# Expert value rows with a second copy of V, narrower and more numerous gather slots, and re-timed sample-token DMAs on the sync queue

A Trainium2 kernel in raw Bass, reviewed for correctness before it was run.

## The reference

~~~python
import math
import jax, jax.numpy as jnp
from jax import lax
import numpy as np
D_MODEL = 1024
BATCH = 1
SEQ = 512
DEPTH = 1
DEC_BATCH = 8
DEC_SEQ = 1
PAST_LEN = 4096
PAGE_SIZE = 128
H_A = 4
DK_A = 128
DV_A = 128
CONV_W = 4
H_B = 4
DK_B = 128
DV_B = 256
ROPE_BASE = 10000.0
CHUNK = 64
N_KEYS = 128
N_EXPERTS = N_KEYS * N_KEYS
PEER_HEADS = 8
PEER_DQ = 256
PEER_TOPK = 16
PEER_BLOCK = 128
EPS = 1e-6
QA = H_A * DK_A
VA = H_A * DV_A
QB = H_B * DK_B
VB = H_B * DV_B
CONV_CH = 2 * QA + VA
IN_SIZES = (CONV_CH, VA, H_A, H_A, QB, QB, VB, VB, D_MODEL, D_MODEL)
IN_DIM = CONV_CH + VA + 2 * H_A + 2 * QB + 2 * VB + 2 * D_MODEL
kernel_name = "hybrid_deltanet_retention_peer_step"
def rmsnorm(x, g):
    xf = x.astype(jnp.float32)
    y = xf * lax.rsqrt(jnp.mean(xf * xf, axis=-1, keepdims=True) + EPS)
    return (y * g.astype(jnp.float32)).astype(x.dtype)
def l2norm(x):
    xf = x.astype(jnp.float32)
    return xf * lax.rsqrt(jnp.sum(xf * xf, axis=-1, keepdims=True) + EPS)
def split_cols(t, sizes):
    out, o = [], 0
    for s in sizes:
        out.append(t[..., o:o + s])
        o += s
    return out
def chunk_len(L):
    return CHUNK if L % CHUNK == 0 else L
def to_chunks(t, C):
    B, L = t.shape[0], t.shape[1]
    return t.reshape((B, L // C, C) + t.shape[2:]).swapaxes(2, 3)
def from_chunks(o):
    B, N, H, C, D = o.shape
    return o.swapaxes(2, 3).reshape(B, N * C, H, D)
def causal_conv(x, buf, w):
    L = x.shape[1]
    xp = jnp.concatenate([buf.astype(x.dtype), x], axis=1)
    out = xp[:, 0:L] * w[0]
    for i in range(1, CONV_W):
        out = out + xp[:, i:i + L] * w[i]
    return jax.nn.silu(out), xp[:, -(CONV_W - 1):]
def rope(x, pos):
    half = x.shape[-1] // 2
    inv = ROPE_BASE ** (-jnp.arange(half, dtype=jnp.float32) / half)
    ang = pos[:, None] * inv[None, :]
    cos = jnp.cos(ang)[None, :, None, :]
    sin = jnp.sin(ang)[None, :, None, :]
    x1, x2 = x[..., :half], x[..., half:]
    return jnp.concatenate([x1 * cos - x2 * sin, x2 * cos + x1 * sin], axis=-1)
def gated_delta(q, k, v, beta, logd, S0):
    f32 = jnp.float32
    C = chunk_len(q.shape[1])
    q, k, v = (to_chunks(t.astype(f32), C) for t in (q, k, v))
    beta, logd = to_chunks(beta, C), to_chunks(logd, C)
    G = jnp.cumsum(logd, axis=-1)
    tril = jnp.tril(jnp.ones((C, C), bool))
    strict = jnp.tril(jnp.ones((C, C), bool), -1)
    decay_in = jnp.exp(jnp.where(tril, G[..., :, None] - G[..., None, :], -jnp.inf))
    kb = k * beta[..., None]
    Lmat = jnp.where(strict, jnp.einsum('bnhid,bnhjd->bnhij', kb, k) * decay_in, 0.0)
    eye = jnp.eye(C, dtype=f32)
    T = lax.linalg.triangular_solve(Lmat + eye, jnp.broadcast_to(eye, Lmat.shape),
                                    left_side=True, lower=True, unit_diagonal=True)
    u = jnp.einsum('bnhij,bnhje->bnhie', T, v * beta[..., None])
    w = jnp.einsum('bnhij,bnhjd->bnhid', T, kb * jnp.exp(G)[..., None])
    qk = jnp.einsum('bnhid,bnhjd->bnhij', q, k) * decay_in
    qg = q * jnp.exp(G)[..., None]
    kd = k * jnp.exp(G[..., -1:] - G)[..., None]
    gC = jnp.exp(G[..., -1])
    def step(S, xs):
        u_c, w_c, qk_c, qg_c, kd_c, g_c = xs
        v_new = u_c - jnp.einsum('bhcd,bhde->bhce', w_c, S)
        o = jnp.einsum('bhcd,bhde->bhce', qg_c, S) + jnp.einsum('bhij,bhje->bhie', qk_c, v_new)
        S = S * g_c[..., None, None] + jnp.einsum('bhcd,bhce->bhde', kd_c, v_new)
        return S, o
    xs = tuple(jnp.moveaxis(t, 1, 0) for t in (u, w, qk, qg, kd, gC))
    S, o = lax.scan(step, S0.astype(f32), xs)
    return from_chunks(jnp.moveaxis(o, 0, 1)), S
def retention(q, k, v, S0):
    f32 = jnp.float32
    C = chunk_len(q.shape[1])
    q, k, v = (to_chunks(t.astype(f32), C) for t in (q, k, v))
    logg = jnp.log1p(-(2.0 ** (-5.0 - jnp.arange(H_B, dtype=f32))))
    idx = jnp.arange(C, dtype=f32)
    tril = jnp.tril(jnp.ones((C, C), bool))
    D = jnp.exp(jnp.where(tril[None], (idx[:, None] - idx[None, :])[None] * logg[:, None, None], -jnp.inf))
    q_dec = jnp.exp((idx[None, :] + 1.0) * logg[:, None])
    k_dec = jnp.exp((C - 1.0 - idx[None, :]) * logg[:, None])
    gC = jnp.exp(C * logg)
    inner = jnp.einsum('bnhij,bnhje->bnhie', jnp.einsum('bnhid,bnhjd->bnhij', q, k) * D, v)
    qd = q * q_dec[:, :, None]
    kd = k * k_dec[:, :, None]
    def step(S, xs):
        inner_c, qd_c, kd_c, v_c = xs
        o = inner_c + jnp.einsum('bhcd,bhde->bhce', qd_c, S)
        S = S * gC[:, None, None] + jnp.einsum('bhcd,bhce->bhde', kd_c, v_c)
        return S, o
    xs = tuple(jnp.moveaxis(t, 1, 0) for t in (inner, qd, kd, v))
    S, o = lax.scan(step, S0.astype(f32), xs)
    return from_chunks(jnp.moveaxis(o, 0, 1)), S
def token_mixers(xn, conv_buf, s_delta, s_ret, pos, w_in, conv_w, a_log, dt_bias,
                 gn_a, gn_b, w_br_a, w_br_b, w_out):
    f32 = jnp.float32
    B, L, _ = xn.shape
    proj = jnp.einsum('bld,de->ble', xn, w_in)
    qkv_a, gate_a, b_a, a_a, q_b, k_b, v_b, gate_b, sel_a, sel_b = split_cols(proj, IN_SIZES)
    qkv_a, conv_new = causal_conv(qkv_a, conv_buf, conv_w)
    q_a, k_a, v_a = split_cols(qkv_a, (QA, QA, VA))
    q_a = l2norm(q_a.reshape(B, L, H_A, DK_A)) * (DK_A ** -0.5)
    k_a = l2norm(k_a.reshape(B, L, H_A, DK_A))
    v_a = v_a.reshape(B, L, H_A, DV_A)
    beta = jax.nn.sigmoid(b_a.astype(f32))
    logd = -jnp.exp(a_log.astype(f32)) * jax.nn.softplus(a_a.astype(f32) + dt_bias.astype(f32))
    o_a, s_delta_new = gated_delta(q_a, k_a, v_a, beta, logd, s_delta)
    o_a = rmsnorm(o_a, gn_a) * jax.nn.silu(gate_a.reshape(B, L, H_A, DV_A).astype(f32))
    o_a = o_a.reshape(B, L, VA).astype(xn.dtype)
    q_b = rope(q_b.reshape(B, L, H_B, DK_B).astype(f32), pos)
    k_b = rope(k_b.reshape(B, L, H_B, DK_B).astype(f32), pos) * (DK_B ** -0.5)
    v_b = v_b.reshape(B, L, H_B, DV_B)
    o_b, s_ret_new = retention(q_b, k_b, v_b, s_ret)
    o_b = rmsnorm(o_b, gn_b) * jax.nn.silu(gate_b.reshape(B, L, H_B, DV_B).astype(f32))
    o_b = o_b.reshape(B, L, VB).astype(xn.dtype)
    merged = (jax.nn.sigmoid(sel_a) * jnp.einsum('blv,vd->bld', o_a, w_br_a)
              + jax.nn.sigmoid(sel_b) * jnp.einsum('blv,vd->bld', o_b, w_br_b))
    return jnp.einsum('bld,de->ble', merged, w_out), conv_new, s_delta_new, s_ret_new
def peer(h, w_q, keys, u_tab, v_tab):
    T = h.shape[0]
    nblk = -(-T // PEER_BLOCK)
    hp = jnp.pad(h, ((0, nblk * PEER_BLOCK - T), (0, 0))).reshape(nblk, PEER_BLOCK, D_MODEL)
    n_cand = PEER_TOPK * PEER_TOPK
    def block(xb):
        q = jnp.einsum('td,de->te', xb, w_q).reshape(PEER_BLOCK, PEER_HEADS, 2, PEER_DQ // 2)
        s = jnp.einsum('thpd,hpkd->thpk', q, keys).astype(jnp.float32)
        s_top, i_top = lax.top_k(s, PEER_TOPK)
        cand = (s_top[:, :, 0, :, None] + s_top[:, :, 1, None, :]).reshape(PEER_BLOCK, PEER_HEADS, n_cand)
        cand_idx = (i_top[:, :, 0, :, None] * N_KEYS + i_top[:, :, 1, None, :]).reshape(PEER_BLOCK, PEER_HEADS, n_cand)
        best, sel = lax.top_k(cand, PEER_TOPK)
        eidx = jnp.take_along_axis(cand_idx, sel, axis=-1)
        gate = jax.nn.softmax(best, axis=-1)
        act = jax.nn.gelu(jnp.einsum('td,thkd->thk', xb, u_tab[eidx]).astype(jnp.float32), approximate=False)
        coef = (gate * act).astype(xb.dtype)
        return jnp.einsum('thk,thkd->td', coef, v_tab[eidx])
    return lax.map(block, hp).reshape(nblk * PEER_BLOCK, D_MODEL)[:T]
def trunk(x, conv_buf, s_delta, s_ret, pos, layer_w, norm_final):
    (norm_mix, w_in, conv_w, a_log, dt_bias, gn_a, gn_b, w_br_a, w_br_b, w_out,
     norm_ffn, peer_wq, peer_keys, peer_u, peer_v) = layer_w
    B, L, _ = x.shape
    h = x
    convs, deltas, rets = [], [], []
    for l in range(DEPTH):
        m, c_new, sd_new, sr_new = token_mixers(
            rmsnorm(h, norm_mix[l]), conv_buf[l], s_delta[l], s_ret[l], pos,
            w_in[l], conv_w[l], a_log[l], dt_bias[l], gn_a[l], gn_b[l], w_br_a[l], w_br_b[l], w_out[l])
        h = h + m
        f = peer(rmsnorm(h, norm_ffn[l]).reshape(B * L, D_MODEL), peer_wq[l], peer_keys[l], peer_u[l], peer_v[l])
        h = h + f.reshape(B, L, D_MODEL)
        convs.append(c_new)
        deltas.append(sd_new)
        rets.append(sr_new)
    return rmsnorm(h, norm_final), jnp.stack(convs), jnp.stack(deltas), jnp.stack(rets)
def setup_inputs(seed: int = 0) -> dict:
    key = jax.random.key(seed)
    ks = jax.random.split(key, 24)
    def nrm(k, shape, scale):
        return jax.random.normal(k, shape, jnp.float32) * scale
    dt = jnp.exp(jax.random.uniform(ks[9], (DEPTH, H_A), jnp.float32, math.log(1e-3), math.log(1e-1)))
    return {
        "x_prompt": nrm(ks[0], (BATCH, SEQ, D_MODEL), 1.0),
        "x_sample": nrm(ks[1], (DEC_BATCH, DEC_SEQ, D_MODEL), 1.0),
        "state_conv_a": nrm(ks[2], (DEPTH, DEC_BATCH, CONV_W - 1, CONV_CH), 1.0),
        "state_delta": nrm(ks[3], (DEPTH, DEC_BATCH, H_A, DK_A, DV_A), DK_A ** -0.5),
        "state_ret": nrm(ks[4], (DEPTH, DEC_BATCH, H_B, DK_B, DV_B), 0.5),
        "norm_mix": 1.0 + nrm(ks[5], (DEPTH, D_MODEL), 0.02),
        "w_in": nrm(ks[6], (DEPTH, D_MODEL, IN_DIM), D_MODEL ** -0.5),
        "conv_w": nrm(ks[7], (DEPTH, CONV_W, CONV_CH), CONV_W ** -0.5),
        "a_log": jnp.log(jax.random.uniform(ks[8], (DEPTH, H_A), jnp.float32, 1.0, 16.0)),
        "dt_bias": dt + jnp.log(-jnp.expm1(-dt)),
        "gn_a": 1.0 + nrm(ks[10], (DEPTH, DV_A), 0.02),
        "gn_b": 1.0 + nrm(ks[11], (DEPTH, DV_B), 0.02),
        "w_br_a": nrm(ks[12], (DEPTH, VA, D_MODEL), VA ** -0.5),
        "w_br_b": nrm(ks[13], (DEPTH, VB, D_MODEL), VB ** -0.5),
        "w_out": nrm(ks[14], (DEPTH, D_MODEL, D_MODEL), D_MODEL ** -0.5),
        "norm_ffn": 1.0 + nrm(ks[15], (DEPTH, D_MODEL), 0.02),
        "peer_wq": nrm(ks[16], (DEPTH, D_MODEL, PEER_HEADS * PEER_DQ), D_MODEL ** -0.5),
        "peer_keys": nrm(ks[17], (DEPTH, PEER_HEADS, 2, N_KEYS, PEER_DQ // 2), (PEER_DQ // 2) ** -0.5),
        "peer_u": nrm(ks[18], (DEPTH, N_EXPERTS, D_MODEL), D_MODEL ** -0.5),
        "peer_v": nrm(ks[19], (DEPTH, N_EXPERTS, D_MODEL), PEER_HEADS ** -0.5),
        "norm_final": 1.0 + nrm(ks[20], (D_MODEL,), 0.02),
    }
def reference(x_prompt, x_sample, state_conv_a, state_delta, state_ret,
              norm_mix, w_in, conv_w, a_log, dt_bias, gn_a, gn_b, w_br_a, w_br_b, w_out,
              norm_ffn, peer_wq, peer_keys, peer_u, peer_v, norm_final):
    layer_w = (norm_mix, w_in, conv_w, a_log, dt_bias, gn_a, gn_b, w_br_a, w_br_b, w_out,
               norm_ffn, peer_wq, peer_keys, peer_u, peer_v)
    B, L = x_prompt.shape[0], x_prompt.shape[1]
    Bs, Ls = x_sample.shape[0], x_sample.shape[1]
    zero_conv = jnp.zeros((DEPTH, B, CONV_W - 1, CONV_CH), x_prompt.dtype)
    zero_delta = jnp.zeros((DEPTH, B, H_A, DK_A, DV_A), jnp.float32)
    zero_ret = jnp.zeros((DEPTH, B, H_B, DK_B, DV_B), jnp.float32)
    pos_p = jnp.arange(L, dtype=jnp.float32)
    y_prompt, conv_p, delta_p, ret_p = trunk(x_prompt, zero_conv, zero_delta, zero_ret, pos_p, layer_w, norm_final)
    pos_s = PAST_LEN + jnp.arange(Ls, dtype=jnp.float32)
    y_sample, conv_s, delta_s, ret_s = trunk(x_sample, state_conv_a, state_delta, state_ret, pos_s, layer_w, norm_final)
    return (y_prompt, y_sample,
            conv_p.astype(x_prompt.dtype), delta_p.astype(x_prompt.dtype), ret_p.astype(x_prompt.dtype),
            conv_s.astype(state_conv_a.dtype), delta_s.astype(state_delta.dtype), ret_s.astype(state_ret.dtype))
_drawn_inputs = setup_inputs
def setup_inputs(seed=0):
    import zlib
    import numpy as np
    out = dict(_drawn_inputs(seed))
    spreads = {}
    factors = {'gn_a': 30.494, 'gn_b': 33.738, 'norm_final': 25.67, 'norm_ffn': 13.162}
    for name, (base, spread) in spreads.items():
        noise = np.random.default_rng([zlib.crc32(name.encode()), seed]).standard_normal(out[name].shape)
        drawn = base * np.exp(spread * noise) if base else spread * noise
        out[name] = __import__('jax').numpy.asarray(drawn.astype(out[name].dtype))
    for name, factor in factors.items():
        out[name] = (out[name] * factor).astype(out[name].dtype)
    return out
~~~

## The kernel before

This version passed the check below.

Parts that the change does not touch are left out, as marked.

~~~python
import numpy as np
from contextlib import ExitStack
import concourse.bass as bass
from concourse import mybir
F32 = mybir.dt.float32
F32R = mybir.dt.float32r
U32 = mybir.dt.uint32
ALU = mybir.AluOpType
ACT = mybir.ActivationFunctionType
AX = mybir.AxisListType
ds = bass.ds
P = 128
D = 1024
DC = D // P
NP_TOK = 512
NS = 8
T = NP_TOK + NS
HALF = T // 2
NT = 5
ROWS = [P, P, P, P, NS]
H = 4
DK = 128
DV_B = 256
QA = H * DK
CONV_W = 4
CONV_CH = 3 * QA
CT = CONV_CH // P
PAD = CONV_W - 1
VB = H * DV_B
IN_DIM = CONV_CH + QA + 2 * H + 2 * H * DK + 2 * VB + 2 * D
COL_GATE_A = CONV_CH
COL_BA = COL_GATE_A + QA
COL_QK_B = COL_BA + 2 * H
COL_V_B = COL_QK_B + 2 * H * DK
COL_GATE_B = COL_V_B + VB
COL_SEL_A = COL_GATE_B + VB
COL_SEL_B = COL_SEL_A + D
EPS = 1e-6
PAST_LEN = 4096
NK = 128
PH = 8
TOPK = 16
GROUP = 32
STACK = 2 * GROUP + NS
HP = 2 * PH
WCOLS = 256
LEVELS = 7
HK = PH * TOPK
NE = NK * NK
PER_ROW = HK * NS // P
RING = 7
DEEP = 3
AHEAD = 5
BT = NP_TOK - P
WROW = D + BT
VALUE_SLOT = D + 2 * P
VALUES = 10
ROWS_FROM = 6
SPREADS = 6
PARTS_AT = (1, 4, 7, 10)
VECTOR_LAST = 1
COPIES = 64
COPY = NE // COPIES
COPY_FROM = {"proj_a": 0, "cv": 12, "dp": 18, "proj_b": 42, "branches": 53, "w_out": 57}
COPY_CHUNKS = {"proj_a": (2, 8), "proj_b": (4, 8), "branches": (4, 8)}
COPY_BEHIND = {"proj_a": 6, "proj_b": 7, "w_out": 7}
SIDE = 2 * H + 2 * DC
SIDE_BESIDE = {"ba": 2, "cv": 8, "dp": 14}
COPIES_BESIDE = {"cv": (1, 6), "dp": (2, 12)}
FAR = -1e30
LOWEST = -3.0e38
def gammas():
    return 1.0 - 2.0 ** (-5.0 - np.arange(H, dtype=np.float64))
def constants():
    i = np.arange(P)
    j_, i_ = i[:, None], i[None, :]
    eye = np.eye(P, dtype=np.float32)
    upto = (j_ <= i_).astype(np.float32)
# ... lines 79 to 120 left out
def wait(eng, sem, value):
    if isinstance(value, int) and value <= 0:
        return
    eng.wait_ge(sem, value)
class Core:
    def __init__(self, nc, ctx):
        self.nc, self.ctx = nc, ctx
    def sb(self, name, shape, dt=F32, ctx=None, side=None):
        return (ctx or self.ctx).enter_context(self.nc.sbuf_tensor(name, shape, dt, side=side))
    def sem(self, name):
        self.sems.append(self.nc.alloc_semaphore(name=name))
        return self.sems[-1]
    def copy_values(self, sp, n):
        part = ds(n * COPY, COPY)
        sp.dma_start(self.value_rows[part, P:P + D], self.peer_uv[part, D:2 * D]).then_inc(self.values_copied, 16)
def phase(build):
    def run(k, *args, **options):
        k.sems = []
        build(k, *args, **options)
        k.nc.clear_and_free_semaphores(k.sems)
        k.nc.all_engine_barrier()
    return run
def staggered(*stages):
    for s in range(NT + len(stages) - 1):
        for n, stage in enumerate(stages):
            if 0 <= s - n < NT:
                stage(s - n, ROWS[s - n])
# ... lines 148 to 280 left out
def stream(k, name, jobs, extra=(), first_raw=None, then=None, beside=(), follow_needs=(), late=()):
    nc = k.nc
    PARTS = 4
    with ExitStack() as ctx:
# ... lines 285 to 293 left out
        FREE_RAW, FREE_PS, FREE_W = 2, 2, 2 * NT
        part = lambda n: slice(n * jobs[0].kc // PARTS, (n + 1) * jobs[0].kc // PARTS)
        copy_from, copy_chunks = COPY_FROM.get(name, 0), COPY_CHUNKS.get(name, (0, 0))
        def plan():
            chunk0, result0, before = 0, FREE_W, 2
            for job in jobs:
                yield job, chunk0, result0, min(before, job.results)
                chunk0, result0, before = chunk0 + 2 * job.steps, result0 + 2 * job.steps * job.results, job.results
        def w_free(eng, job, result0, least, i, b):
            if b == 0:
                eng.wait_ge(products, result0 + 2 * job.results * i - least)
            else:
                eng.wait_ge(products, result0 + 2 * job.results * i)
        def chunks(eng, job, chunk0, go):
            first = int(chunk0 == 0)
            if first:
                go(0, 0)
                go(0, 1)
            if job.steps > first:
                with eng.Fori(first, job.steps) as i:
                    for b in range(2):
                        go(i, b)
        with nc.Block() as block:
            @block.sync
            def _(sp):
                for job, chunk0, _r, _l in plan():
                    def load(i, b):
                        very_first = chunk0 == 0 and isinstance(i, int) and i == 0
                        if very_first and b == 0:
                            for n in range(PARTS if first_raw is None else 0):
                                sp.dma_start(raw[0][:, part(n), :], job.w[:, part(n), 0:WCOLS]).then_inc(w_first[n], 16)
                            return
                        sp.wait_ge(w_lo_done, chunk0 + 2 * i + b + 1)
                        sp.dma_start(raw[b][:, 0:job.kc, :],
                                     job.w[:, :, ds((2 * i + b) * WCOLS, WCOLS)]).then_inc(w_loaded[b], 16)
                        if very_first:
                            for n, ((dst, src), done) in enumerate(zip(extra, extra_done)):
                                if n not in late:
                                    sp.dma_start(dst, src).then_inc(done, 16)
                        elif copy_chunks[0] <= chunk0 + 2 * (0 if chunk0 else 1) and chunk0 < copy_chunks[1]:
                            k.copy_values(sp, copy_from + chunk0 - copy_chunks[0] + 2 * i + b)
                    chunks(sp, job, chunk0, load)
                    if job is jobs[0]:
                        for n in late:
                            sp.dma_start(*extra[n]).then_inc(extra_done[n], 16)
                for n in range(COPY_BEHIND.get(name, 0)):
                    k.copy_values(sp, copy_from + copy_chunks[1] - copy_chunks[0] + n)
                if then is not None:
                    sp.wait_ge(w_lo_done, FREE_RAW + 2 * sum(job.steps for job in jobs) - 1)
                    sp.dma_start(raw[0][:, :, :], then).then_inc(then_loaded, 16)
                    sp.wait_ge(then_loaded, 16)
                for done in extra_done:
                    sp.wait_ge(done, 16)
            @block.scalar
            def _(act):
                def split(job, chunk0, result0, least, i, b):
                    act.wait_ge(w_loaded[b], 16 * (i + chunk0 // 2 + b))
                    w_free(act, job, result0, least, i, b)
                    act.activation(whi[b][:, 0:job.kc, :], raw[b][:, 0:job.kc, :], ACT.Copy).then_inc(w_hi_done, 1)
                gated = [job for job in jobs if job.gate is not None]
                def step(here, i, after):
                    job, chunk0, result0, least = here
                    for b in range(2):
                        for n in range(job.results):
                            q = b * job.results + n
                            if n == job.results // 2:
                                if b == 0:
                                    split(*here, i, 1)
                                elif after is not None:
                                    split(*after)
                            if job.gate is not None:
                                act.wait_ge(extra_done[gated.index(job)], 16)
                                g = flat(job.gate)[:, ds((4 * i + q) * T, T)]
                                act.activation(g, g, ACT.Sigmoid)
# ... lines 368 to 371 left out
                            else:
                                act.activation(job.out(i, b, n), ps[0:ROWS[n], 0, 0:WCOLS], job.func).then_inc(taken, 1)
                plans = list(plan())
                for n in range(PARTS):
                    if first_raw is None:
                        act.wait_ge(w_first[n], 16)
                    act.activation(whi[0][:, part(n), :], raw[0][:, part(n), :], ACT.Copy).then_inc(first_hi, 1)
                for n, here in enumerate(plans):
                    last = here[0].steps - 1
# ... lines 381 to 385 left out
            def _(dve):
                own = Own(dve, dve_own)
                dve.sem_inc(w_lo_done, FREE_RAW)
                def split(job, chunk0, result0, least, i, b):
                    if chunk0 == 0 and b == 0 and isinstance(i, int) and i == 0:
                        for n in range(PARTS):
                            dve.wait_ge(first_hi, n + 1)
                            dve.tensor_tensor(wlo[0][:, part(n), :], raw[0][:, part(n), :],
                                              whi[0][:, part(n), :].bitcast(F32), ALU.subtract).then_inc(first_lo, 1)
                        dve.wait_ge(first_lo, PARTS)
                        dve.sem_inc(w_lo_done, 1)
                        return
                    dve.wait_ge(w_hi_done, chunk0 + 2 * i + b)
                    w_free(dve, job, result0, least, i, b)
                    dve.tensor_tensor(wlo[b][:, 0:job.kc, :], raw[b][:, 0:job.kc, :],
                                      whi[b][:, 0:job.kc, :].bitcast(F32), ALU.subtract).then_inc(w_lo_done, 1)
                def follow(job, chunk0, result0, least, i, b):
                    for q in range((2 * i + b) * job.results, (2 * i + b + 1) * job.results):
                        dve.wait_ge(taken, FREE_PS + result0 - FREE_W + q + 1)
# ... lines 405 to 432 left out
            def _(pe):
                def products_of(job, chunk0, result0, i, b, n):
                    q = b * job.results + n
                    pe.wait_ge(taken, result0 - FREE_W + 2 * job.results * i + q + 1)
# ... lines 437 to 454 left out
                for job, chunk0, result0, least in plan():
# ... lines 456 to 461 left out
                    if job.steps > first:
                        with pe.Fori(first, job.steps) as i:
                            for b in range(2):
                                pe.wait_ge(w_lo_done, FREE_RAW + chunk0 + 2 * i + b + 1)
                                for n in range(job.results):
                                    products_of(job, chunk0, result0, i, b, n)
def mm3(pe, out, kc, left, lhi, llo, right, rhi, rlo, before=None):
    for c in range(kc):
        if before is not None:
# ... lines 471 to 475 left out
class Side:
# ... lines 477 to 531 left out
    def round(self, act, n):
        if n < len(self.tiles):
            act.wait_ge(self.loaded[n % 2], 16 * (n // 2 + 1))
            wait(act, self.products, 2 * n - 2)
            act.activation(self.w_hi[n % 2][:, :, :], self.raw[n % 2][:, :, :], ACT.Copy).then_inc(self.rounded, 1)
    def on_scalar(self, act, first=0, last=None, open_=True):
        if first == 0 and open_:
            self.round(act, 0)
# ... lines 540 to 655 left out
def convolve(k, a, o, pre, k_tok, v_tok, st):
# ... lines 657 to 659 left out
    with ExitStack() as ctx:
# ... lines 661 to 675 left out
        FIRST = side.halves
        AHEAD = 2
# ... lines 678 to 793 left out
def delta_solve(k, pre, k_tok, v_tok, beta, logd, masks, kept):
    nc = k.nc
    NCH = 4
    KEYS_AT = range(2 * NCH, 3 * NCH)
    with ExitStack() as ctx:
        LT, X, XT, QK, kbg, gC = kept
        B = k.sb("B", [P, 2, H, P], F32, ctx)
        Y = k.sb("Y", [P, 2, H, P], F32, ctx)
        dec = k.sb("dec", [P, H, P], F32, ctx)
        eg = k.sb("eg", [P, 2, H, P], F32, ctx)
        G = k.sb("G", [P, NCH, H], F32, ctx)
# ... lines 805 to 985 left out
class StateUpdate:
    def __init__(self, k, name, S, keys, key_of, values, decay, out, banks):
        self.k, self.S, self.keys, self.key_of, self.values, self.decay, self.out = k, S, keys, key_of, values, decay, out
        self.width, self.banks = S.shape[3], banks
# ... lines 990 to 998 left out
    def on_tensor(self, pe, n):
# ... lines 1000 to 1002 left out
        for j in range(self.per_bank):
            h = u * self.per_bank + j
            ins = pe.matmul(self.k.pb[self.banks[n % len(self.banks)]][:, j * self.width:(j + 1) * self.width],
                            self.key_of[0:STACK, b % 2, h * P:(h + 1) * P],
                            self.values[0:STACK, h * self.width:(h + 1) * self.width], start=True, stop=True)
        ins.then_inc(self.outer, 1)
    def on_vector(self, dve, n):
# ... lines 1010 to 1037 left out
def delta_finish(k, a, o, pre, k_tok, v_tok, beta, logd, gate, kept, hi, lo, early):
    nc = k.nc
    NCH, BH, ROW_Q = 4, NS * H, 32
    LT, X, XT, QK, kbg, gC = kept
    with ExitStack() as ctx:
# ... lines 1043 to 1047 left out
        ss = sb("ss", [P, NT, H])
        key_of, key_rows, value_rows = (sb(n, shape, F32R) for n, shape in
            (("key_of", [STACK, 2, QA]), ("key_rows", [STACK, QA]), ("value_rows", [STACK, QA])))
        sq, (qs, t1, dv) = XT[:, 0, :, :], (XT[0:NS, n, :, :].rearrange("p h e -> p (h e)") for n in range(1, NCH))
        sem = lambda n: k.sem("df_" + n)
# ... lines 1053 to 1058 left out
        early_loaded, cleared, squared, rooted, ready, turned, hi_done, lo_done, stacked = (sem(n) for n in
            ("early", "cleared", "squared", "rooted", "ready", "turned", "hi_done", "lo_done", "stacked"))
        states = StateUpdate(k, "ds", S_sample, key_rows, key_of, value_rows, lambda b, h: spread_g[:, b, h:h + 1],
                             o["delta_s"][0], (0, 2))
        key_stack, value_stack = Stack(k, "ds_keys", key_rows, True), Stack(k, "ds_values", value_rows, False)
        bank = lambda n: k.pb[n].rearrange("p (h t) -> p h t", h=H)
        tok = lambda x, t: x[:, t, :].rearrange("p (h e) -> p h e", h=H)
        heads = lambda x, r=NS: x[0:r, :].rearrange("p (h e) -> p h e", h=H)
        chunk = lambda t: slice(t * P, (t + 1) * P)
        new_v = lambda t: vn if t else X[:, 0, :, :]
        uw_banks = lambda t: (2, 3) if t % 2 == 0 else (0, 1)
        turn_bank = lambda t: (7, 1)[t % 2]
        sample_keys, sample_v = k_tok[0:NS, NT - 1, :], v_tok[:, NT - 1, :]
        with nc.Block() as block:
            @block.sync
            def _(sp):
                for n in range(0, NS, 2):
                    sp.dma_start(S_sample[:, n:n + 2, :, :].rearrange("p b h v -> p (b h) v"),
                                 a["state_delta"][0, n:n + 2].rearrange("b h k v -> k (b h) v")).then_inc(loaded[n // 2], 16)
                begin(sp, early, early_loaded)
                sp.wait_ge(s_done, NCH)
                sp.dma_start(o["delta_p"][0, 0].rearrange("h k v -> k h v"), S[:, (NCH - 1) % 2, :, :]).then_inc(stored, 16)
                states.on_sync(sp)
                sp.wait_ge(stored, 16)
                wait(sp, early_loaded, 16 * len(early))
            @block.gpsimd
            def _(pool):
                pool.memset(kq[:, :, :, :], 0.0).then_inc(kq_cleared, 1)
                key_stack.on_gpsimd(pool)
                value_stack.on_gpsimd(pool)
            @block.tensor
            def _(pe):
                def uw(t):
# ... lines 1092 to 1165 left out
            def _(dve):
                own = Own(dve, own_s)
                def state(t):
# ... lines 1169 to 1174 left out
                    if t + 1 < NCH:
                        own.fence(dve.tensor_tensor(S_decayed[:, :, :], S[:, t % 2, :, :], head_bc(gC[:, t + 1, :], P, P), ALU.mult))
                def values(t):
                    dve.wait_ge(ws_mm, t)
                    dve.tensor_tensor(vn[:, :, :], X[:, t, :, :], bank(4), ALU.subtract).then_inc(vn_done, 1)
# ... lines 1180 to 1303 left out
def retention(k, a, o, qk_b, v_b, kb_tok, S_sample, key_rows, value_rows, gate, hi, lo, early):
    nc = k.nc
    NCH = 4
    ORDER = [NCH, *range(NCH)]
    with ExitStack() as ctx:
        A = k.sb("rp_A", [P, 2, H, P], F32, ctx)
        qd = k.sb("rp_qd", [P, 2, H, P], F32, ctx)
        S = k.sb("rp_S", [P, H, DV_B], F32, ctx)
# ... lines 1312 to 1316 left out
        key_of = k.sb("rs_key_of", [STACK, 2, QA], F32R, ctx)
        key_stack, value_stack = Stack(k, "rs_keys", key_rows, True), Stack(k, "rs_values", value_rows, False)
        keys_turned, keys_copied, key_stacked, value_stacked = (k.sem("rs_" + n) for n in
            ("keys_turned", "keys_copied", "key_stacked", "value_stacked"))
        sample_values, sample_keys = v_b[0:NS, NT - 1, :], k.pb[1][0:NS, :]
        KEY_BANKS = (2, 3, 4, 2)
# ... lines 1323 to 1326 left out
        early_loaded, squared, rooted, ready, turned, hi_done, lo_done, cleared = (k.sem("gate_b_" + n) for n in
            ("early", "squared", "rooted", "ready", "turned", "hi_done", "lo_done", "cleared"))
        states = StateUpdate(k, "rs", S_sample, key_rows, key_of, value_rows, lambda b, h: float(gammas()[h]),
                             o["ret_s"][0], (1,))
        v = lambda t, h: v_b[:, t, h * DV_B:(h + 1) * DV_B]
        o_ps, s_ps, r_ps = (lambda h, n=n: k.pv[n][:, h // 2, (h % 2) * DV_B:(h % 2 + 1) * DV_B] for n in (2, 1, 3))
        chunk = lambda t: slice(t * P, (t + 1) * P)
        heads = lambda x: x.rearrange("p (h e) -> p h e", h=H)
        turn_ps = lambda c, r: k.pb[6 + c].rearrange("p (n t) -> p n t", n=4)[:, :, 0:r]
        with nc.Block() as block:
            @block.sync
            def _(sp):
                begin(sp, early, early_loaded)
                states.on_sync(sp)
                sp.wait_ge(s_done, NCH)
                sp.dma_start(o["ret_p"][0, 0].rearrange("h k v -> k h v"), S[:, :, :]).then_inc(stored, 16)
                sp.wait_ge(stored, 16)
                wait(sp, early_loaded, 16 * len(early))
            @block.gpsimd
            def _(pool):
                key_stack.on_gpsimd(pool)
                value_stack.on_gpsimd(pool)
            @block.tensor
            def _(pe):
                def scores(t):
                    wait(pe, a_done, t)
# ... lines 1353 to 1536 left out
def experts(k, a, o, x_hi, x_lo, x_first, h_store, again, q, keys, keysT, h_tok, gains_row, h_out, uv_row):
    nc = k.nc
    TILES = NT - 1
    UNITS = TILES * PH
    SAMPLE = UNITS
    SLOTS = TILES * HK + PER_ROW
    PAIRS = HK + PER_ROW
    LAST = TILES - 1
# ... lines 1545 to 1559 left out
    with ExitStack() as ctx:
        sb = lambda n, s, dt=F32: k.sb("ex_" + n, s, dt, ctx)
        w_raw = [sb(f"w_raw{b}", [P, DC, P]) for b in range(DEEP)]
        w_hi, w_lo = ([sb(f"{n}{b}", [P, DC, P], F32R) for b in range(DEEP)] for n in ("w_hi", "w_lo"))
        z_rows = sb("z_rows", [P, DEEP, BT])
        q_s = sb("q_s", [P, HP, PH * NS])
        spread = q_s[:, :, :].rearrange("p a b -> p (a b)")[:, 0:SPREADS * P].rearrange("p (n c) -> p n c", c=P)
# ... lines 1567 to 1580 left out
        x_of = lambda t: x_first if t == 0 else x_rest[:, t - 1, :]
        v_rows = flat(uv_row)
        sem = lambda n: k.sem("ex_" + n)
        several = lambda n, count: [k.sem(f"ex_{n}{b}") for b in range(count)]
        w_loaded, z_stored = several("w_loaded", DEEP), several("z_stored", DEEP)
        rounded, split_v, split_p, z_mm, z_made = (sem(n) for n in ("rounded", "split_v", "split_p", "z_mm", "z_made"))
        q_mm, q_done, s_mm, s_free, own_s, idx_ready, expd, cleared, gated = (sem(n) for n in
            ("q_mm", "q_done", "s_mm", "s_free", "own", "idx_ready", "expd", "cleared", "gated"))
        pair_loaded, value_loaded = several("pair_loaded", RING), several("value_loaded", VALUES)
        dotted, weighed, spread_done, diagonal, v_done, vector_done = (sem(n) for n in
            ("dotted", "weighed", "spread_done", "diagonal", "v_done", "vector_done"))
        h_loaded, stored = several("h_loaded", 2), several("stored", 2)
        summed, squared, rooted, ready = (sem(n) for n in ("summed", "squared", "rooted", "ready"))
        gain_loaded, x_out, x_in, sample_out, sample_in = (sem(n) for n in
            ("gain_loaded", "x_out", "x_in", "sample_out", "sample_in"))
        h_stored, norm_cleared, norm_squared, norm_rooted, x_made = (sem(n) for n in
            ("h_stored", "norm_cleared", "norm_squared", "norm_rooted", "x_made"))
        keys_turned, keys_done, x_turned, hi_done, lo_done = (sem(n) for n in
            ("keys_turned", "keys_done", "x_turned", "hi_done", "lo_done"))
        first_q, first_taken = sem("first_q"), sem("first_taken")
        k.sems.append(k.values_copied)
        norm_ms, squares = sb("norm_ms", [P, NT]), uv_row[:, 3, 0:D]
        tile = lambda t: slice(t * P, t * P + ROWS[t])
# ... lines 1604 to 1606 left out
        def gate_of(n):
            return gate[:, n // TOPK, n % TOPK:n % TOPK + 1] if n < TILES * HK else gate_s[:, n % HK:n % HK + 1]
        def by_dve(i):
            return i not in (2, 3, 4)
        def lowered(eng, i):
            if by_dve(i):
                eng.wait_ge(split_v, sum(by_dve(m) for m in range(i + 1)))
            else:
                eng.wait_ge(split_p, sum(not by_dve(m) for m in range(i + 1)))
        def multiplied(eng, i):
            kind, n = blocks[i]
# ... lines 1618 to 1621 left out
        def lower(eng, i):
            eng.wait_ge(rounded, i + 1)
            b = i % DEEP
            eng.tensor_tensor(w_lo[b][:, :, :], w_raw[b][:, :, :], w_hi[b][:, :, :].bitcast(F32),
                              ALU.subtract).then_inc(split_v if by_dve(i) else split_p, 1)
        def row_used(eng, p):
            if p in by_vector:
                eng.wait_ge(vector_done, on_vector[p + 1])
            else:
                eng.wait_ge(v_done, on_tensor[p + 1])
        def value_at(b):
            first = PAIRS % RING * 2 * D
            upto = (RING * 2 * D - first) // VALUE_SLOT
            return first + b * VALUE_SLOT if b < upto else (b - upto) * VALUE_SLOT
        def value_slot(p):
            at, n = value_at((p - PAIRS) % VALUES), order[p]
            before, after = (P, 0) if n // HK == 1 else (0, P * (n // HK - 1))
            z = at if n // HK == 1 else at + D + P * (n // HK - 2)
            return v_rows[:, at:at + D + before + after], v_rows[:, at + before:at + before + D], v_rows[:, z:z + P]
        def score_bank(j):
            return k.pb[6 + j % 2][:, 0:2 * NK]
        with nc.Block() as block:
            @block.sync
            def _(sp):
                def fetch(j):
                    t, r = tiles[j], ROWS[tiles[j]]
                    wait(sp, stored[j % 2], 16 * (j // 2))
                    sp.dma_start(fin[0:r, j % 2, :], h_store[t * P:t * P + r, :]).then_inc(h_loaded[j % 2], 16)
                def result(j):
                    t = tiles[j]
                    out = o["y_p"][0, t * P:(t + 1) * P, :] if t < TILES else o["y_s"][:, 0, :]
                    sp.wait_ge(ready, j + 1)
                    sp.dma_start(out, fin[0:ROWS[t], j % 2, :]).then_inc(stored[j % 2], 16)
                    if j + 2 < NT:
                        fetch(j + 2)
                def load(i):
                    kind, n = blocks[i]
                    if i >= DEEP:
                        lowered(sp, i - DEEP)
                    src = a["peer_wqt"][n] if kind == "q" else a["peer_ut"][n]
                    sp.dma_start(w_raw[i % DEEP][:, :, :], src).then_inc(w_loaded[i % DEEP], 16)
                def store(b):
                    sp.wait_ge(z_made, b + 1)
                    to = k.value_rows[b * P:(b + 1) * P, :]
                    sp.dma_start(to[:, 0:P], z_rows[:, b % DEEP, 0:P]).then_inc(z_stored[b % DEEP], 16)
                    sp.dma_start(to[:, P + D:WROW], z_rows[:, b % DEEP, P:BT]).then_inc(z_stored[b % DEEP], 16)
                load(0)
                load(1)
                for dst, src in h_out:
                    sp.dma_start(dst, src).then_inc(h_stored, 16)
                load(2)
                sp.wait_ge(h_stored, 32)
                fetch(0)
                fetch(1)
                for i, (kind, n) in enumerate(blocks):
                    if i + DEEP < len(blocks):
                        load(i + DEEP)
                    if i and blocks[i - 1][0] == "z":
                        store(blocks[i - 1][1])
                    if i == 8:
                        sp.wait_ge(x_made, NT)
                        sp.dma_start(again["x"], x_of(TILES)[0:NS, :]).then_inc(x_out, 16)
                        sp.wait_ge(x_out, 16)
                    if i == 124:
                        sp.wait_ge(gated, place[SAMPLE] + 1)
                        sp.wait_ge(idx_ready, place[SAMPLE] + 1)
                        for name, x in (("eidx", eidx), ("gate", gate)):
                            per_head = again[name].rearrange("(b h j) c -> h b (j c)", b=NS, h=PH)
                            for h in range(PH):
                                sp.dma_start(per_head[h], x[h * NS:(h + 1) * NS, SAMPLE, :]).then_inc(sample_out, 16)
                    if i == 126:
                        sp.wait_ge(sample_out, 16 * 2 * PH)
                        sp.dma_start(eidx_s[:, :], again["eidx"]).then_inc(sample_in, 16)
                        sp.dma_start(gate_s[:, :], again["gate"]).then_inc(sample_in, 16)
                    if i == 12:
                        each = P // NS
                        for b in range(NS):
                            sp.dma_start(x_rep[b * each:(b + 1) * each, :],
                                         again["x"][b:b + 1, :].to_broadcast([each, D])).then_inc(x_in, 16)
                    if i == len(blocks) - 1:
                        lowered(sp, len(blocks) - 2)
                        sp.dma_start(gain, a["norm_final"].unsqueeze(0).to_broadcast([P, D])).then_inc(gain_loaded, 16)
                store(blocks[-1][1])
                for j in range(NT):
                    result(j)
                sp.wait_ge(stored[0], 16 * 3)
                sp.wait_ge(stored[1], 16 * 2)
            @block.gpsimd
            def _(pool):
                def gather_pair(p):
# ... lines 1712 to 1722 left out
                    if p >= RING:
                        row_used(pool, p - RING)
                    index = eidx[:, u, n % TOPK:n % TOPK + 1] if u < SAMPLE else eidx_s[:, n % HK:n % HK + 1]
                    pool.indirect_dma_start(uv_row[:, p % RING, :], None, a["peer_uv"][0],
                                            bass.IndirectOffsetOnAxis(ap=index, axis=0)).then_inc(pair_loaded[p % RING], 16)
                def gather_value(p):
                    n = order[p]
                    u = n // TOPK
                    if n % TOPK == 0:
                        pool.wait_ge(idx_ready, place[u] + 1)
                    b = (p - PAIRS) % VALUES
                    if p >= PAIRS + VALUES:
                        row_used(pool, p - VALUES)
                    else:
                        slots = range(value_at(b) // (2 * D), (value_at(b) + VALUE_SLOT - 1) // (2 * D) + 1)
                        for before in range(PAIRS - RING, PAIRS):
                            if before % RING in slots:
                                row_used(pool, before)
                    pool.indirect_dma_start(value_slot(p)[0], None, k.value_rows,
                                            bass.IndirectOffsetOnAxis(ap=eidx[:, u, n % TOPK:n % TOPK + 1], axis=0),
                                            element_offset=0 if n // HK == 1 else P).then_inc(value_loaded[b], 16)
                for i in (2, 3, 4):
                    lower(pool, i)
                for p in range(AHEAD):
                    gather_pair(p)
                for p in range(AHEAD, PAIRS):
                    gather_pair(p)
                pool.wait_ge(k.values_copied, 16 * COPIES)
                for b in range(DEEP):
                    pool.wait_ge(z_stored[b], 32 * len(range(b, NE // P, DEEP)))
                for p in range(PAIRS, SLOTS):
                    gather_value(p)
            @block.tensor
            def _(pe):
                def queries(i, n):
                    lowered(pe, i)
                    for h in range(2):
                        wait(pe, q_done, 2 * n + h - 1)
                        mm3(pe, k.pb[4 + h][:, 0:HALF], DC, lambda x, c: x[:, c, :], w_hi[i % DEEP], w_lo[i % DEEP],
                            lambda x, c: x[:, c, h * HALF:(h + 1) * HALF], x_hi, x_lo).then_inc(q_mm, 1)
                def activities(i, b):
                    lowered(pe, i)
                    wait(pe, z_made, b - 1)
                    mm3(pe, k.pb[b % 2][:, 0:BT], DC, lambda x, c: x[:, c, :], w_hi[i % DEEP], w_lo[i % DEEP],
                        lambda x, c: x[:, c, P:NP_TOK], x_hi, x_lo).then_inc(z_mm, 1)
                def scores(u):
# ... lines 1769 to 1786 left out
                def add_row(p):
                    t = order[p] // HK
                    r, j = ROWS[t], tiles.index(t)
                    begins = ends[j - 1]
                    first = all(m in by_vector for m in range(begins, p))
                    last = all(m in by_vector for m in range(p + 1, ends[j]))
                    if first and j >= 2:
                        pe.wait_ge(summed, j - 1)
                    if first and j == 2:
                        pe.wait_ge(z_made, NE // P)
                    if p < PAIRS:
# ... lines 1798 to 1800 left out
                    else:
                        m = p - PAIRS
                        pe.wait_ge(value_loaded[m % VALUES], 16 * (m // VALUES + 1))
                        pe.wait_ge(diagonal, on_tensor[p + 1] - PER_ROW)
                        v = value_slot(p)[1]
                    for c in range(2):
                        ins = pe.matmul(k.pv[j % 2][0:r, c, :], spread[:, on_tensor[p] % SPREADS, 0:r],
                                        v[:, c * 512:(c + 1) * 512], start=first, stop=last)
                    ins.then_inc(v_done, 1)
                def turn_keys(g):
# ... lines 1811 to 1858 left out
            def _(act):
                def upper(i):
                    b = i % DEEP
                    act.wait_ge(w_loaded[b], 16 * (i // DEEP + 1))
                    if i >= DEEP:
                        multiplied(act, i - DEEP)
# ... lines 1865 to 1872 left out
                def activate(b):
                    act.wait_ge(z_mm, b + 1)
                    wait(act, z_stored[b % DEEP], 32 * (b // DEEP))
                    act.activation(z_rows[:, b % DEEP, :], k.pb[b % 2][:, 0:BT], ACT.Gelu).then_inc(z_made, 1)
                def weight(u):
                    r = rows(u)
# ... lines 1879 to 1962 left out
            def _(dve):
# ... lines 1964 to 1999 left out
                def experts_of(u):
# ... lines 2001 to 2009 left out
                    fence(dve, dve.scalar_tensor_tensor(eidx[0:r, u, :], res[0:r, 0, :], float(NK), res[0:r, 1, :],
                                                        ALU.mult, ALU.add), idx_ready, place[u] + 1)
                def retrieve(u, part=None):
                    for n, step in enumerate((axes_first, axes_second, pairs, experts_of)):
                        if part is None or part == n:
# ... lines 2015 to 2035 left out
                def picked(p):
                    n, m = order[p], p - PAIRS
                    z = value_slot(p)[2]
                    dve.wait_ge(gated, place[n // TOPK] + 1)
                    dve.wait_ge(value_loaded[m % VALUES], 16 * (m // VALUES + 1))
                    if p in by_vector:
                        own.fence(dve.tensor_tensor_reduce(z, z, k.eye, gate_of(n), 0.0, ALU.mult, ALU.add, coef[:, n:n + 1]))
# ... lines 2043 to 2141 left out
def program(nc, a, o, h_store, side_dram, again, value_rows):
    w_in = a["w_in"][0]
    with ExitStack() as whole:
        k = Core(nc, whole)
        k.pv = [whole.enter_context(nc.psum_tensor(f"ps{n}", [P, 2, 512], F32)) for n in range(4)]
# ... lines 2147 to 2151 left out
        k.values_copied = nc.alloc_semaphore(name="values_copied")
# ... lines 2153 to 2230 left out
INPUTS = ("x_prompt", "x_sample", "state_conv_a", "state_delta", "state_ret", "norm_mix", "w_in", "conv_w",
          "a_log", "dt_bias", "gn_a", "gn_b", "w_br_a", "w_br_b", "w_out", "norm_ffn", "peer_keys",
          "norm_final")
PAIRED = ("peer_u", "peer_v")
OUTPUTS = {
# ... lines 2236 to 2239 left out
def build(nc, shapes):
    a = {n: nc.dram_tensor("in_" + n, s, F32, kind="ExternalInput").ap() for n, s in shapes.items()}
    o = {n: nc.dram_tensor("out_" + n, s, F32, kind="ExternalOutput").ap() for n, s in OUTPUTS.items()}
    side_dram = nc.dram_tensor("side", (P, SIDE, T), F32, kind="Internal").ap()
    again = {n: nc.dram_tensor("again_" + n, s, dt, kind="Internal").ap()
             for n, s, dt in (("x", (NS, D), F32), ("eidx", (P, PER_ROW), U32), ("gate", (P, PER_ROW), F32))}
    h_store = nc.dram_tensor("h_store", (T, D), F32, kind="Internal").ap()
    value_rows = nc.dram_tensor("value_rows", (NE, WROW), F32, kind="Internal").ap()
# ... lines 2248 to 2263 left out
~~~

## The change

Each row of `value_rows` now holds V twice, laid out as z1, V, z2, z3, V, so each of prompt tiles 1 to 3 finds its activation block directly beside a V. One gather then always moves `D + P` elements instead of up to `D + 2 * P`, and twelve slots fit where ten did. The 64 additional V copies are spread over earlier phases on the sync queue. The `x_out` wait moves to block 12, and the round trip of the sample indices and gates through DRAM is issued and awaited at later block indices, so that the queue stalls less.

~~~diff
--- before.py
+++ after.py
@@ -51,19 +51,22 @@
 RING = 7
 DEEP = 3
 AHEAD = 5
 BT = NP_TOK - P
-WROW = D + BT
-VALUE_SLOT = D + 2 * P
-VALUES = 10
+AGAIN = D + BT
+WROW = D + AGAIN
+VALUE_SLOT = D + P
+VALUES = 12
 ROWS_FROM = 6
 SPREADS = 6
 PARTS_AT = (1, 4, 7, 10)
 VECTOR_LAST = 1
 COPIES = 64
 COPY = NE // COPIES
 COPY_FROM = {"proj_a": 0, "cv": 12, "dp": 18, "proj_b": 42, "branches": 53, "w_out": 57}
 COPY_CHUNKS = {"proj_a": (2, 8), "proj_b": (4, 8), "branches": (4, 8)}
+AGAIN_IN = {"proj_a": 7, "df": 17, "proj_b": 6, "rs": 16, "branches": 4, "w_out": 4}
+AGAIN_CHUNKS = {"proj_a": 54, "proj_b": 60}
 COPY_BEHIND = {"proj_a": 6, "proj_b": 7, "w_out": 7}
 SIDE = 2 * H + 2 * DC
 SIDE_BESIDE = {"ba": 2, "cv": 8, "dp": 14}
 COPIES_BESIDE = {"cv": (1, 6), "dp": (2, 12)}
@@ -129,11 +132,15 @@
         return (ctx or self.ctx).enter_context(self.nc.sbuf_tensor(name, shape, dt, side=side))
     def sem(self, name):
         self.sems.append(self.nc.alloc_semaphore(name=name))
         return self.sems[-1]
-    def copy_values(self, sp, n):
+    def copy_values(self, sp, n, to=P):
         part = ds(n * COPY, COPY)
-        sp.dma_start(self.value_rows[part, P:P + D], self.peer_uv[part, D:2 * D]).then_inc(self.values_copied, 16)
+        sp.dma_start(self.value_rows[part, to:to + D], self.peer_uv[part, D:2 * D]).then_inc(self.values_copied, 16)
+    def copy_again(self, sp, name):
+        first = sum(list(AGAIN_IN.values())[:list(AGAIN_IN).index(name)])
+        for n in range(first, first + AGAIN_IN[name]):
+            self.copy_values(sp, n, AGAIN)
 def phase(build):
     def run(k, *args, **options):
         k.sems = []
         build(k, *args, **options)
@@ -331,14 +338,18 @@
                                 if n not in late:
                                     sp.dma_start(dst, src).then_inc(done, 16)
                         elif copy_chunks[0] <= chunk0 + 2 * (0 if chunk0 else 1) and chunk0 < copy_chunks[1]:
                             k.copy_values(sp, copy_from + chunk0 - copy_chunks[0] + 2 * i + b)
+                            if name in AGAIN_CHUNKS:
+                                k.copy_values(sp, AGAIN_CHUNKS[name] + chunk0 - copy_chunks[0] + 2 * i + b, AGAIN)
                     chunks(sp, job, chunk0, load)
                     if job is jobs[0]:
                         for n in late:
                             sp.dma_start(*extra[n]).then_inc(extra_done[n], 16)
                 for n in range(COPY_BEHIND.get(name, 0)):
                     k.copy_values(sp, copy_from + copy_chunks[1] - copy_chunks[0] + n)
+                if name in AGAIN_IN:
+                    k.copy_again(sp, name)
                 if then is not None:
                     sp.wait_ge(w_lo_done, FREE_RAW + 2 * sum(job.steps for job in jobs) - 1)
                     sp.dma_start(raw[0][:, :, :], then).then_inc(then_loaded, 16)
                     sp.wait_ge(then_loaded, 16)
@@ -1075,8 +1086,9 @@
                 for n in range(0, NS, 2):
                     sp.dma_start(S_sample[:, n:n + 2, :, :].rearrange("p b h v -> p (b h) v"),
                                  a["state_delta"][0, n:n + 2].rearrange("b h k v -> k (b h) v")).then_inc(loaded[n // 2], 16)
                 begin(sp, early, early_loaded)
+                k.copy_again(sp, "df")
                 sp.wait_ge(s_done, NCH)
                 sp.dma_start(o["delta_p"][0, 0].rearrange("h k v -> k h v"), S[:, (NCH - 1) % 2, :, :]).then_inc(stored, 16)
                 states.on_sync(sp)
                 sp.wait_ge(stored, 16)
@@ -1336,8 +1348,9 @@
         with nc.Block() as block:
             @block.sync
             def _(sp):
                 begin(sp, early, early_loaded)
+                k.copy_again(sp, "rs")
                 states.on_sync(sp)
                 sp.wait_ge(s_done, NCH)
                 sp.dma_start(o["ret_p"][0, 0].rearrange("h k v -> k h v"), S[:, :, :]).then_inc(stored, 16)
                 sp.wait_ge(stored, 16)
@@ -1634,11 +1647,10 @@
             upto = (RING * 2 * D - first) // VALUE_SLOT
             return first + b * VALUE_SLOT if b < upto else (b - upto) * VALUE_SLOT
         def value_slot(p):
             at, n = value_at((p - PAIRS) % VALUES), order[p]
-            before, after = (P, 0) if n // HK == 1 else (0, P * (n // HK - 1))
-            z = at if n // HK == 1 else at + D + P * (n // HK - 2)
-            return v_rows[:, at:at + D + before + after], v_rows[:, at + before:at + before + D], v_rows[:, z:z + P]
+            z, v = (at + D, at) if n // HK == 2 else (at, at + P)
+            return v_rows[:, at:at + VALUE_SLOT], v_rows[:, v:v + D], v_rows[:, z:z + P]
         def score_bank(j):
             return k.pb[6 + j % 2][:, 0:2 * NK]
         with nc.Block() as block:
             @block.sync
@@ -1663,9 +1675,9 @@
                 def store(b):
                     sp.wait_ge(z_made, b + 1)
                     to = k.value_rows[b * P:(b + 1) * P, :]
                     sp.dma_start(to[:, 0:P], z_rows[:, b % DEEP, 0:P]).then_inc(z_stored[b % DEEP], 16)
-                    sp.dma_start(to[:, P + D:WROW], z_rows[:, b % DEEP, P:BT]).then_inc(z_stored[b % DEEP], 16)
+                    sp.dma_start(to[:, P + D:AGAIN], z_rows[:, b % DEEP, P:BT]).then_inc(z_stored[b % DEEP], 16)
                 load(0)
                 load(1)
                 for dst, src in h_out:
                     sp.dma_start(dst, src).then_inc(h_stored, 16)
@@ -1680,21 +1692,21 @@
                         store(blocks[i - 1][1])
                     if i == 8:
                         sp.wait_ge(x_made, NT)
                         sp.dma_start(again["x"], x_of(TILES)[0:NS, :]).then_inc(x_out, 16)
-                        sp.wait_ge(x_out, 16)
-                    if i == 124:
+                    if i == 126:
                         sp.wait_ge(gated, place[SAMPLE] + 1)
                         sp.wait_ge(idx_ready, place[SAMPLE] + 1)
                         for name, x in (("eidx", eidx), ("gate", gate)):
                             per_head = again[name].rearrange("(b h j) c -> h b (j c)", b=NS, h=PH)
                             for h in range(PH):
                                 sp.dma_start(per_head[h], x[h * NS:(h + 1) * NS, SAMPLE, :]).then_inc(sample_out, 16)
-                    if i == 126:
+                    if i == 129:
                         sp.wait_ge(sample_out, 16 * 2 * PH)
                         sp.dma_start(eidx_s[:, :], again["eidx"]).then_inc(sample_in, 16)
                         sp.dma_start(gate_s[:, :], again["gate"]).then_inc(sample_in, 16)
                     if i == 12:
+                        sp.wait_ge(x_out, 16)
                         each = P // NS
                         for b in range(NS):
                             sp.dma_start(x_rep[b * each:(b + 1) * each, :],
                                          again["x"][b:b + 1, :].to_broadcast([each, D])).then_inc(x_in, 16)
@@ -1739,16 +1751,16 @@
                             if before % RING in slots:
                                 row_used(pool, before)
                     pool.indirect_dma_start(value_slot(p)[0], None, k.value_rows,
                                             bass.IndirectOffsetOnAxis(ap=eidx[:, u, n % TOPK:n % TOPK + 1], axis=0),
-                                            element_offset=0 if n // HK == 1 else P).then_inc(value_loaded[b], 16)
+                                            element_offset=(0, P, AGAIN - P)[n // HK - 1]).then_inc(value_loaded[b], 16)
                 for i in (2, 3, 4):
                     lower(pool, i)
                 for p in range(AHEAD):
                     gather_pair(p)
                 for p in range(AHEAD, PAIRS):
                     gather_pair(p)
-                pool.wait_ge(k.values_copied, 16 * COPIES)
+                pool.wait_ge(k.values_copied, 16 * 2 * COPIES)
                 for b in range(DEEP):
                     pool.wait_ge(z_stored[b], 32 * len(range(b, NE // P, DEEP)))
                 for p in range(PAIRS, SLOTS):
                     gather_value(p)
~~~

## The check

The check is the build for the chip, then a run in the instruction-level simulator with its race detector on. The run must end, and the outputs must be finite and agree with the reference within bounds. The ways it can end:

A. it passes
B. a data race: two accesses to the same memory (SBUF, PSUM or DRAM) that nothing orders, a PSUM bank conflict among them
C. a semaphore race: a wait that different increments can meet, or an increment or clear that is not ordered with a wait and can change what the wait sees
D. deadlock or hang: instructions wait on each other for ever, whether the build finds the cycle, the simulator stops, or the run times out
E. NaN or inf turns up in an output or on the way
F. wrong values: finite, but they differ from the reference by more than the check allows
G. a read of memory that was never written or still holds another tile's data, or an access out of bounds
H. the build refuses the kernel: no space, an operand or instruction that the hardware rules do not allow, or a check of the builder such as low-precision accumulation
I. the chip stops the program with an error

## The review, before the run

**Row layout.** `BT` is 384, `AGAIN` is 1408 and `WROW` is 2432.
- The columns are z1 at 0:128, V at 128:1152, z2 at 1152:1280, z3 at 1280:1408 and V again at 1408:2432.
- `to[:, P + D:AGAIN]` is 256 wide, which matches `z_rows[:, b % DEEP, P:BT]`.
- The offsets `(0, P, AGAIN - P)` are 0, 128 and 1280. With 1152 elements each they read z1|V, V|z2 and z3|V.
- The last read ends at 1280 + 1152 = 2432, exactly the row end.
- `value_slot` takes z behind V only for tile 2, which agrees. Value slots cover 520 − 136 = 384 entries, tiles 1 to 3, so the tuple index stays within 0..2.

**Coverage of the second copy.** A missed part would be unwritten DRAM.
- `AGAIN_IN` sums to 7 + 17 + 6 + 16 + 4 + 4 = 54, giving parts 0..53 by prefix sums.
- The chunk copies share the old branch, so they run as often as the old ones. `proj_a` runs six, parts 54..59. `proj_b` runs four, parts 60..63.
- All 64 parts of 256 rows are written once.
- The increments total 128 × 16 = 2048, which equals `16 * 2 * COPIES`. The only visible wait is for the full total, so in-flight DMAs sharing the semaphore cannot satisfy it early.
- `values_copied` joins `k.sems` only in `experts`, so earlier phase clears do not touch it.

**DRAM ordering.** The second copies write columns disjoint from the first copies and from `store`. The gathers follow the full `values_copied` wait and the `z_stored` waits.

**SBUF slots.** `v_rows` has 7 × 2048 = 14336 elements, and `first` is (136 % 7) × 2048 = 6144.
- `upto` is 8192 // 1152 = 7, so slots 0..6 occupy 6144..14208. Slots 7..11 occupy 0..5760. None overlap.
- The first use of each slot waits for every ring row it touches. For example slot 1 spans 7296..8447, rows 3 and 4, and pairs 129 and 130 are awaited. Slots 8 and 10 also straddle two rows and both are covered.
- Later use waits `row_used(pool, p - VALUES)`.
- `value_loaded` has `VALUES` semaphores, and its consumers use the same modulus and quotient.
- The unused gap 5120..6144 shrinks to 5760..6144. That would matter only if unshown code used the gap as scratch. The one visible alias, `squares`, sits at ring row 3, which value slots already covered.

**Tensor and vector use.** PE waits for `value_loaded` and for `diagonal`. The vector-path `tensor_tensor_reduce` writes z in place, disjoint from V in the slot. PSUM use is unchanged.

**Sample x round trip.** The `x_out` wait moved from block 8 to block 12, immediately before the reads of `again["x"]` on the same engine. The ordering holds.

**Sample indices and gates.** This is the place of least trust.
- The writes to `again` start at block 126. At 129 the sync engine waits for 16 × 16 = 256 on `sample_out`, then loads `eidx_s` and `gate_s`.
- Waiting later for `gated` and `idx_ready` can only relax that side.
- The risk is a cycle: the vector engine could need a sample pair before lowering the blocks that let sync reach 129.
- Step 129 needs `lowered(129)` for `load(132)` and `z_made` for block 128.
- The vector schedule is not shown. With `ROWS_FROM = 6` and 136 pairs over 144 blocks, at most one row per block puts pair 128 at block 134 or later, after 129. That leaves at least five blocks of margin, and the 144 blocks make 129 reachable.

**Build limits.** Slots live in the existing `uv_row`, so SBUF does not grow. Two more semaphores bring `experts` to about 70. `value_rows` becomes about 152 MiB of DRAM, against 24 GiB per core pair. The extra DMA in the sync loop has the same dynamic form as its neighbour.

**Numerics.** V is copied bit for bit, so products and accumulation order are unchanged.

Chances: A 86%, B 3%, C 1%, D 5%, E 1%, F 1%, G 1%, H 2%, I 0%.

Forecast: A

## The result

The version passed the check. It also gave the right result on a Trainium2 chip.

## Which parts matter

Each of these was run through the same check:

- the change without its part at lines 1638 to 1667 (from `before, after = (P, 0) if n // HK == 1 else (0, P * (n // HK - 1))`) of the kernel before: was refused by the build ("AssertionError: in_.size() = 32768, out.size() = 163840 in_.shape = (128, 256), out.shape = (128, 1280) /   line 146, in run: build(k, *args, **options) /   line 1657, in experts: @block.sync")
- the change without its part at lines 1697 to 1750 (from `each = P // NS`) of the kernel before: failed with a semaphore race ("SemaphoreRace: Pool (I-22889) clears semaphore 155:ex_x_out from 16 to 0 but is not ordered after these increments of it, which may then land after it: /   SP (I-8194) (incremented it to 16)")

## Why

**The second copy is complete.** `AGAIN_IN` sums to 7 + 17 + 6 + 16 + 4 + 4 = 54, and `copy_again` turns it into parts 0 to 53 by prefix sums. The chunk copies add 54 to 59 in `proj_a` and 60 to 63 in `proj_b`; `branches` shares that branch but is not in `AGAIN_CHUNKS`.

Both copies together make 128 DMAs of 16 increments, which is 2048, and `pool.wait_ge(k.values_copied, 16 * 2 * COPIES)` asks for exactly that. DMAs may share this semaphore because, in the code shown, only the full total is awaited; the Trainium skill's DMA page says an intermediate value does not tell which bytes have landed. The old total of 1024 is only half of the increments, and a total above 2048 would leave Pool waiting for ever (neither was run alone).

**The row pieces do not collide.** `AGAIN` is 1408 and `WROW` is 2432. The second store now ends at `AGAIN`, so it is 256 wide like its source and stops where the second V begins. With the part at lines 1638 to 1667 left out, the store keeps `WROW` as its end. The build refuses it, because 128 × 1280 = 163840 elements do not match 128 × 256 = 32768. That run stops at the store, so it does not test the new `value_slot`.

**Offsets and slot views agree.** The gather offsets 0, 128 and 1280 give z1|V, V|z2 and z3|V, each 1152 wide. `(at + D, at) if n // HK == 2 else (at, at + P)` reads them that way. The old offset for tile 3 would fetch V and z2 while the slot is read as z then V, so values would be wrong (not run alone).

**Twelve slots are the limit.** `first` is 6144 and `upto` is 8192 // 1152 = 7. Slots 0 to 6 end at 14208 of 14336, and slots 7 to 11 fill 0 to 5760. A thirteenth slot would cover 5760 to 6912 and run into slot 0 (not run). On first use, each slot waits through `row_used(pool, before)` for every ring row it covers, including slots that straddle two rows. Later uses wait on `row_used(pool, p - VALUES)`.

**The moved `x_out` wait has two jobs.** It stands at block 12 before the reads of `again["x"]`, after the write issued at block 8. It also orders the increment before the semaphore clear at the end of the phase. The run without the part from `each = P // NS` has no `x_out` wait and fails with a semaphore race on the clear of `ex_x_out`. That part also holds the new gather offset and the new copy total, so the run does not test the output values for those two. It also shows no report for the DRAM reads at block 12, which are issued before that clear.

**The sample round trip.** In code order sync waits at block 126 for `gated` and `idx_ready`, then at block 129 for 256 on `sample_out`, then loads `eidx_s` and `gate_s`. A cycle would close if an engine had to consume a sample pair, or a row gathered behind one, before releasing a block that sync must pass to reach 129. The vector schedule is left out; the passing run shows that no such cycle closes, but not how many blocks of margin remain.

The runs do not settle whether the new timing is faster.

## On a chip

The version also gave the right result on a Trainium2 chip, so what stays open is whether every run's timing does, and whether the re-timed queue is faster; nothing shown measures either. The Trainium skill's DMA page says DMAs are ordered only by their completion semaphores, and the visible waits in the code ask for full counts.

## The review in hindsight

The forecast of A was right. The deciding steps were the part count, which found all 64 second copies written once and 2048 increments against the wait, and the slot arithmetic, which placed twelve slots without overlap.

The review checked the moved `x_out` wait only against the reads of `again["x"]`. It did not say that the same wait is what orders the increment before the phase-end clear in `clear_and_free_semaphores`; the run without it failed there, not on the data.

The five-block margin for the sample pairs was inferred from `ROWS_FROM` and a pair count, without the schedule. The pass agrees that there is no deadlock but does not confirm the margin.

## What to carry to other kernels

When a DMA wait is moved later, check both that it still precedes every reader and that some wait still orders the increments before the semaphore clear; here the moved wait is what does so. When a row layout in DRAM grows, recheck every slice that ended at the old width: here a store left at `WROW` was refused by the build. When many DMAs in flight together share one semaphore, recount all increments and wait for the full total, because by the Trainium skill's DMA page a partial count does not say which data has landed.
